# Transformer layer: banded and latent attention, then a gated convolutional MLP

A Trainium2 kernel in Tile, and a series of changes to it. Each change is traced through the code, then its result is given.

The kernel computes one layer over 1024 tokens of width 1024: modulation, two attention branches, an output projection and a gated MLP with a convolution. Most matrix products split each operand into a high and a low part and accumulate three matmuls per pair in PSUM. Projection work is written as generators that `fill_step` takes from the head of `fillers`, between the score and value steps of the attention units. Scratch tiles come from tagged pools such as `R`, `A`, `sq`, `mm` and `T`, each with a fixed number of slots that a tile keeps until its last read or write. Data dependences are tracked between engines, and `issue_after` adds an order on one engine where the code asks for it.

## The kernel

This version passes the check below. Parts that the changes do not touch are left out, as marked.

~~~python
import contextlib
import math
from contextlib import ExitStack
import numpy as np
import concourse.bacc as bacc
import concourse.bass as bass
import concourse.tile as tile
from concourse import mybir
from concourse.bass_utils import run_bass_kernel_spmd
from concourse.masks import make_identity
F32 = mybir.dt.float32
F32R = mybir.dt.float32r
F16 = mybir.dt.float16
BF16 = mybir.dt.bfloat16
I32 = mybir.dt.int32
AF = mybir.ActivationFunctionType
ALU = mybir.AluOpType
AX = mybir.AxisListType
PSUM = bass.MemoryType.PSUM
MUL, ADD, SUB, MIN, MAX = ALU.mult, ALU.add, ALU.subtract, ALU.min, ALU.max
P = 128
D = 1024
S = 1024
NT = S // P
ND = D // P
FF = 2816
NF = FF // P
EPS = 1e-6
BIG = 1e30
MASK = 2.0 ** 100
QR, KVR, ROPE, NOPE, VD = 256, 128, 32, 64, 64
QK = NOPE + ROPE
HD = 64
NM = QR + KVR + ROPE
GRP = 2
GSTEP, LAG = 2, 4
NPRE = 10
DEPTH = 3
OFF_S, OFF_P, OFF_V = 400, 200, 200
P_BUFS, HL_BUFS, TB = 3, 4, 1
MODE_C = "1111"
MODE_M = "1111"
PSCALE, VSCALE = 2.0 ** 15, 2.0 ** 14
R_CA, R_MLA = 1.9, 0.5
C_C, C_GA, C_GM, C_B, C_GQL, C_GKL = 0, 8, 16, 24, 72, 74
C_CAQ, C_CAK, C_MQ, C_MK = 75, 76, 77, 78
C_INV, C_RQ, C_RK = 79, 95, 127
C_RB = 159
C_CV = 167
NC_PACK = C_CV + 44 * 4
TWO_PI = 2.0 * math.pi
MAGIC = 12582912.0
def _grid(x, q):
    return round(x / q) * q
def layer_kernel(ctx, tc, I, out):
    nc = tc.nc
    pe, act, dve, pool, sp = nc.tensor, nc.scalar, nc.vector, nc.gpsimd, nc.sync
    def f32(ap):
        return ap.bitcast(F32)
    def scale_pool(o, i, s):
        pool.tensor_scalar(o, i, s, 1.0, op0=MUL, op1=MUL)
    def hi_of(eng, o, i):
        if eng == "a":
            act.activation(o, i, AF.Copy)
        elif eng == "p":
            pool.tensor_scalar(o, i, 1.0, 0.0, op0=MUL, op1=ADD)
        else:
            dve.tensor_copy(o, i)
    def lo_of(eng, o, i, hi):
        (pool if eng == "p" else dve).tensor_tensor(o, i, f32(hi), op=SUB)
    cst = ctx.enter_context(tc.tile_pool(name="cst", bufs=1))
    dram = ctx.enter_context(tc.tile_pool(name="dram", bufs=1, space=bass.MemoryType.DRAM))
    oT_d = dram.tile([ND, P, S], F32, name="oT_d")
    part_d = dram.tile([NT, P, D], F32, name="part_d")
    ga_d = dram.tile([P, D], F32, name="ga_d")
    x1_d = dram.tile([NT, P, D], F32, name="x1_d")
    g_d = dram.tile([7, NF // 2, P, 512], F32, name="g_d")
    pk = cst.tile([P, C_CV], F32, name="pk")
    sp.dma_start(pk[:], I["pack"][:, :C_CV])
    pos_i = cst.tile([P, NT], I32, name="pos_i")
    ident = cst.tile([P, P], F32, name="ident")
    make_identity(nc, ident)
    ones = cst.tile([P, P], F32, name="ones")
    pool.memset(ones[:], 1.0)
    nhalf = cst.tile([P, 1], F32, name="nhalf")
    pool.memset(nhalf[:], -0.5)
    modT = cst.tile([P, 4, ND], F32, name="modT")
    cs = cst.tile([P, ND], F32, name="cs")
    act.activation(cs[:], pk[:, C_C:C_C + ND], AF.Silu)
    gk_ca = cst.tile([P, 1], F32, name="gk_ca")
    dve.scalar_tensor_tensor(gk_ca[:], pk[:, C_CAQ:C_CAQ + 1], -(HD ** -0.5),
                             pk[:, C_CAK:C_CAK + 1], op0=MUL, op1=MUL)
    gk_m = cst.tile([P, 1], F32, name="gk_m")
# ... lines 94 to 97 left out
    def rsqrt_mean(r, ss, n, cols=None):
        sc = ss if cols is None else ss[:, cols]
        pool.tensor_scalar(sc, sc, 1.0 / n, EPS, op0=MUL, op1=ADD)
        anchor["r"] = pool.tensor_tensor(r, ss, nhalf[:].to_broadcast(list(r.shape)), op=ALU.pow).ins
    right = tc.tile_pool(name="hw", bufs=1, side="right")
    hw = right.__enter__()
    att_pg = tc.tile_pool(name="apg", bufs=1, side="left")
    apg = att_pg.__enter__()
    tabq = apg.tile([P, NT, 64], F32, name="tabq")
    tabk = apg.tile([P, NT, 64], F32, name="tabk")
    kr = apg.tile([P, NT, ROPE], F32, name="kr")
    ssr = cst.tile([P, NT], F32, name="ssr")
    psA = tc.tile_pool(name="psA", bufs=1, space=PSUM)
    ps = psA.__enter__()
    startp = tc.tile_pool(name="start", bufs=1, side="left")
    st = startp.__enter__()
    def rtile(name, shape=(P, 512), dt=F32):
        return apg.tile(list(shape), dt, name=name, tag="R", bufs=4)
    def qtile(name):
        return apg.tile([P, 512], F32, name=name, tag="sq", bufs=2)
    def atile(name):
        return apg.tile([P, 512], F32, name=name, tag="A", bufs=4)
    def pgtile(shape, dt, name):
        return apg.tile(shape, dt, name=name, tag="pg", bufs=6)
    def gemm3(pt, pairs, start=True, stop=True):
        n = len(pairs)
        for i, (sh, sl, mh, ml) in enumerate(pairs):
            pe.matmul(pt, sh, mh, start=(start and i == 0), stop=False)
            pe.matmul(pt, sh, ml, start=False, stop=False)
            last = pe.matmul(pt, sl, mh, start=False, stop=(stop and i == n - 1))
        anchor["pe"] = last.ins
    trail = []
    def gemm3_f(pt, pairs, step=GSTEP):
        n, w = len(pairs), pt.shape[-1]
        for i0 in range(0, n, step):
            part = pairs[i0:i0 + step]
            if len(trail) > LAG:
                with tc.issue_after(trail[-1 - LAG]):
                    gemm3(pt, part, i0 == 0, i0 + step >= n)
            else:
                gemm3(pt, part, i0 == 0, i0 + step >= n)
            yield 3 * len(part) * max(107, w / 2.4 + 2.5)
    def load_w(*a, **k):
        tiles = []
        for _ in load_steps(tiles, *a, **k):
            pass
        return tiles
    def load_steps(tiles, name, src, ncol, he="a", ssw=None):
        for k in range(ND):
            if ncol <= 256:
                w = hw.tile([P, 2, 256], F32R, name=f"{name}s{k}", tag="ws", bufs=16)
                hi, lo = w[:, 0, :ncol], w[:, 1, :ncol]
            else:
                wh = hw.tile([P, 512], F32R, name=f"{name}h{k}", tag="ws", bufs=16)
                wl = hw.tile([P, 512], F32R, name=f"{name}l{k}", tag="ws", bufs=16)
                hi, lo = wh[:, :ncol], wl[:, :ncol]
            for c0 in range(0, ncol, 256):
                c = slice(c0, min(c0 + 256, ncol))
                raw = hw.tile([P, 256], F32, name=f"{name}r{k}_{c0}", tag="wr", bufs=3)
# ... lines 157 to 161 left out
                hi_of(he, hi[:, c], rw)
                lo_of("p", lo[:, c], rw, hi[:, c])
            tiles.append((hi, lo))
            yield
    sp.dma_start(pos_i[:], I["pos"])
    wada = {}
    def load_ada(dd, c):
        w = st.tile([P, 2, 512], F32, name=f"adaw_{dd}_{c}", tag="wa", bufs=5)
        anchor["ada"] = sp.dma_start(w[:], I["w_ada_a"][dd][:, 2 * c:2 * c + 2]).ins
        wada[dd, c] = w
# ... lines 172 to 174 left out
    ssx = cst.tile([P, NT], F32, name="ssx")
    rx = cst.tile([P, NT], F32, name="rx")
    for t in range(NT):
        xt = pgtile([P, D], F32, f"x{t}") if t < 4 else st.tile([P, D], F32, name=f"x{t}", tag="x", bufs=4)
        sp.dma_start(xt[:], I["x"][t * P:(t + 1) * P, :])
        xs.append(xt)
    for t in range(NT):
        xt = xs[t]
        junk = st.tile([P, D], mybir.dt.bfloat16, name=f"xj{t}", tag="hv", bufs=2)
# ... lines 184 to 186 left out
    def mod_transpose(src, k, h, row, pspool, psum_tag, pb, hpool, tag, tmp, nbuf, veng, leng):
        pt = pspool.tile([P, 512], F32, name=f"ht_ps{row}_{k}_{h}", tag=psum_tag, bufs=pb)
        for j in range(4):
            pe.transpose(pt[:, j * P:(j + 1) * P], src(j), ident[:])
        pg = hpool.tile([P, 2, 512], F32R, name=f"hT{row}_{k}_{h}", tag=tag, bufs=nbuf)
        a, b = modT[:, row, k:k + 1], modT[:, row + 1, k:k + 1]
        anchor["act"] = act.activation(pg[:, 0], pt[:], AF.Identity, scale=a, bias=b).ins
        v = tmp.tile([P, 512], F32, name=f"hv{row}_{k}_{h}", tag="hv", bufs=2)
# ... lines 195 to 203 left out
    qk0 = [ps.tile([P, 1024], F32, name=f"qk0_{i}", tag="S", bufs=2) for i in range(2)]
    accs = {}
    ssw0 = cst.tile([P, ND], F32, name="ssw0")
    wv0, wv0r = [], []
    def wv0_load():
        with tc.issue_after(anchor["ada"]):
            for k in range(ND):
                r = st.tile([P, 256], F32, name=f"wv0_r{k}", tag="wvr", bufs=8)
                anchor["sp"] = sp.dma_start(r[:], I["w_v"][0][:, k, :]).ins
                wv0r.append(r)
    def wv0_split(k):
        w = hw.tile([P, 2, 256], F32R, name=f"wv0_s{k}", tag="ws", bufs=16)
        junk = st.tile([P, 512], F32, name=f"wv0_j{k}", tag="wvj", bufs=1)
        with tc.issue_after(anchor["lov"]), tc.issue_after(anchor["lop"]):
            hi_of("v", w[:, 0], wv0r[k][:])
            lo_of("p", w[:, 1], wv0r[k][:], w[:, 0])
            dve.tensor_tensor_reduce(junk[:, :256], wv0r[k][:], wv0r[k][:], 1.0, 0.0, MUL, ADD,
                                     accum_out=ssw0[:, k:k + 1])
        wv0.append((w[:, 0], w[:, 1]))
    def ada_pair(dd):
        acc = rtile(f"adacc_{dd}")
        for k in range(ND):
            w = wada[dd, k // 2][:, k % 2]
# ... lines 227 to 232 left out
    for d in range(ND):
# ... lines 234 to 240 left out
        pt = ps.tile([P, 512], F32, name=f"p_ada{d}", tag="mm", bufs=2)
        for i in range(2):
            c0 = half * 256 + i * P
            pe.matmul(pt[:, i:i + 1], accs[dd][:, c0:c0 + P], ones[:, 0:1], start=True, stop=True)
        tmp = cst.tile([P, 1], F32, name=f"adat{d}", tag="adat", bufs=2)
        dve.tensor_scalar(tmp[:], pt[:, 0:1], pk[:, C_B + 8 + d:C_B + 9 + d], 1.0, op0=ADD, op1=ADD)
# ... lines 247 to 260 left out
    att = tc.tile_pool(name="att", bufs=1, side="left", reuse_waits="tile")
    at = att.__enter__()
    vscale = {}
    def pow2_scale(nm, ssw, b2, n, fac):
        t = cst.tile([P, 3, ND], F32, name=f"vs{nm}")
        dve.tensor_tensor(t[:, 0, :n], ssw, b2, op=MUL)
        pt = ps.tile([P, 512], F32, name=f"vsp{nm}", tag="mm", bufs=2)
        pe.matmul(pt[:, :n], ones[:], t[:, 0, :n], start=True, stop=True)
        dve.tensor_reduce(t[:, 1, 0:1], pt[:, :n], axis=AX.X, op=ADD)
        dve.tensor_scalar(t[:, 1, 0:1], t[:, 1, 0:1], fac, 1e-30, op0=MUL, op1=ADD)
        pool.tensor_tensor(t[:, 1, 1:2], t[:, 1, 0:1], nhalf[:], op=ALU.pow)
        ab = cst.tile([P, 2], F32, name=f"vab{nm}")
# ... lines 273 to 279 left out
    hb = cst.tile([P, ND], F32, name="hb")
    dve.tensor_tensor(hb[:], modT[:, 1, :], modT[:, 1, :], op=MUL)
    hb2 = cst.tile([P, ND], F32, name="hb2")
    dve.tensor_tensor(hb2[:], modT[:, 0, :], modT[:, 0, :], op=MUL)
    dve.scalar_tensor_tensor(hb[:], hb[:], 1.0 / D, hb2[:], op0=MUL, op1=ADD)
    gb2 = cst.tile([P, 1], F32, name="gb2")
    dve.tensor_tensor(gb2[:], pk[:, C_GKL:C_GKL + 1], pk[:, C_GKL:C_GKL + 1], op=MUL)
    def qk_norm(src_psum, nm, qn, j0, eng=pool):
        raw = rtile(f"raw{nm}")
        act.activation(raw[:], src_psum, AF.Copy)
        sq = qtile(f"sq{nm}")
        anchor["act"] = act.activation(sq[:], raw[:], AF.Square).ins
        ss = cst.tile([P, 8], F32, name=f"ss{nm}", tag="ss", bufs=4)
        r = cst.tile([P, 8], F32, name=f"r{nm}", tag="rr", bufs=4)
# ... lines 294 to 298 left out
    def proj2(pt, t0, w, ncol):
        for i in range(2):
            h, j = divmod(t0 + i, 4)
            sl = slice(j * P, (j + 1) * P)
            yield from gemm3_f(pt[:, i * ncol:(i + 1) * ncol],
                               [(hT[k, h][:, 0, sl], hT[k, h][:, 1, sl]) + w[k] for k in range(ND)])
    qns, vts = {}, {}
    ahead = {}
    def coming(key):
        if key not in ahead:
# ... lines 309 to 313 left out
            else:
                ssw = cst.tile([P, ND], F32, name=f"ssw{key[1]}")
# ... lines 316 to 318 left out
    def one_ahead(key):
        g, tiles, _ = coming(key)
        if len(tiles) < (4 if key == "m" else ND):
            with tc.issue_after(anchor["act"]):
                next(g)
    def weights(key):
        g, tiles, ssw = coming(key)
        with tc.issue_after(anchor["act"]):
            for _ in g:
                pass
        return tiles, ssw
    def f_qk(p):
# ... lines 331 to 334 left out
        for t in range(0, NT, 2):
            pt = ps.tile([P, 512], F32, name=f"ipq{p}_{t}", tag="mm", bufs=2)
            yield from proj2(pt, t, w, 256)
            qk_norm(pt[:], f"{p}_{t}", qns[p, t // 4], t % 4)
    def f_v(pp):
        w, ssw = weights(f"v{pp}") if pp else (wv0, ssw0)
        for t in range(0, NT, 2):
            h, j = divmod(t, 4)
            if t == 0:
                for i in range(2):
                    vts[2 * pp + i] = apg.tile([P, NT, 2, 2, 64], F16, name=f"v{2 * pp + i}", tag="v16", bufs=3)
            pt = ps.tile([P, 512], F32, name=f"ipv{pp}_{t}", tag="mm", bufs=2)
# ... lines 347 to 360 left out
    ex = cst.tile([P, 1], F32, name="ex")
    with tc.issue_after(anchor["act"]):
        act.activation(ex[:], nhalf[:], AF.Exp)
    def f_ada():
        steps = [(m, n, k) for m in (2, 3, 4) for n in range(2) for k in range(ND)]
        wt = {}
        def load(i):
            if i < len(steps):
                m, n, k = steps[i]
                wt[i] = atile(f"aw{m}_{n}_{k}")
                c0 = m * D + n * 512
                with tc.issue_after(anchor["sp"]):
                    sp.dma_start(wt[i][:], I["w_ada"][k * P:(k + 1) * P, c0:c0 + 512])
# ... lines 374 to 377 left out
        for i, (m, n, k) in enumerate(steps):
            if k == 0:
                acc = atile(f"aacc{m}_{n}")
            load(i + 2)
            with tc.issue_after(anchor["dve"]):
# ... lines 383 to 390 left out
            pt = ps.tile([P, 512], F32, name=f"p_ada{m}_{n}", tag="mm", bufs=2)
# ... lines 392 to 396 left out
            else:
                for j in range(4):
                    pe.matmul(pt[:, j:j + 1], acc[:, j * P:(j + 1) * P], ones[:, 0:1], start=True, stop=True)
                act.activation(modT[:, 3 if m == 3 else 2, 4 * n:4 * n + 4], pt[:, 0:4], AF.Copy)
            yield 0
# ... lines 402 to 405 left out
    def gate_bcast(pt, acc, c0, w, alloc):
        br = alloc(f"brow{c0}")
        sp.dma_start(br[0:1, :w], I["b_ada"][:, c0:c0 + w])
        dve.tensor_tensor(acc[0:1, :w], acc[0:1, :w], br[0:1, :w], op=ADD)
        pe.matmul(pt, ones[:], acc[:, :w], start=True, stop=True)
    latT, lat = {}, {}
    def rope_apply(o, x, tab, t, nh, tmp, eng=pool):
        a = tmp[:, 0:nh * 32].rearrange("p (a b) -> p a b", a=nh)
        b = tmp[:, nh * 32:2 * nh * 32].rearrange("p (a b) -> p a b", a=nh)
        ct = tab[:, t:t + 1, 0:32].to_broadcast([P, nh, 32])
        sn = tab[:, t:t + 1, 32:64].to_broadcast([P, nh, 32])
        eng.tensor_tensor(a, x, ct, op=MUL)
        eng.tensor_tensor(b, x, sn, op=MUL)
        eng.tensor_tensor(o[:, :, 0:16], a[:, :, 0:16], b[:, :, 16:32], op=SUB)
        eng.tensor_tensor(o[:, :, 16:32], a[:, :, 16:32], b[:, :, 0:16], op=ADD)
    def f_m():
# ... lines 422 to 424 left out
        for t in range(NT):
            h, j = divmod(t, 4)
            sl = slice(j * P, (j + 1) * P)
            pt = ps.tile([P, 512], F32, name=f"mp_{t}", tag="mm", bufs=2)
            yield from gemm3_f(pt[:, :NM], [(hT[k, h][:, 0, sl], hT[k, h][:, 1, sl]) + w[k] for k in range(ND)])
            raw = atile(f"lat_{t}") if h else rtile(f"lat_{t}")
            act.activation(raw[:, :NM], pt[:, :NM], AF.Copy)
            sq = qtile(f"msq_{t}")
            ss = cst.tile([P, 2], F32, name=f"mss_{t}", tag="ss", bufs=4)
            r = cst.tile([P, 2], F32, name=f"mr_{t}", tag="rr", bufs=4)
# ... lines 435 to 443 left out
            if t == 5:
                up_raw(0, rtile)
            if t == 3:
                yield from lat_pages(0)
    def lat_pages(h):
        for b in range(3):
            ptt = ps.tile([P, 512], F32, name=f"lt_ps{h}_{b}", tag="T", bufs=TB)
            for jj in range(4):
                pe.transpose(ptt[:, jj * P:(jj + 1) * P], lat[4 * h + jj][:, b * P:(b + 1) * P], ident[:])
            pg = pgtile([P, 2, 512], F32R, f"latT{h}_{b}")
            gain = pk[:, C_GQL + b:C_GQL + b + 1]
            act.activation(pg[:, 0], ptt[:], AF.Copy, scale=gain)
            dve.scalar_tensor_tensor(pg[:, 1], ptt[:], gain, f32(pg[:, 0]), op0=MUL, op1=SUB)
            latT[b, h] = pg
            yield 436
    def rope_tables():
        cnt = [0]
        buf = [pgtile([P, 8, NT, 16], F32, f"rt{i}") for i in range(2)]
        def T():
            n = cnt[0] % 10
            cnt[0] += 1
            return buf[n // 8][:, n % 8]
        keep = (buf[1][:, 6], buf[1][:, 7])
        def rnd(src, q, o=None):
            o = T() if o is None else o
            dve.tensor_scalar(o, src, q, MAGIC, op0=MUL, op1=ADD)
            dve.tensor_scalar(o, o, MAGIC, None, op0=SUB)
            return o
        def fma(n, c, b):
            o = T()
            dve.scalar_tensor_tensor(o, n, c, b, op0=MUL, op1=ADD)
            return o
# ... lines 476 to 485 left out
        pf = cst.tile([P, NT], F32, name="pf")
# ... lines 487 to 528 left out
    G = {}
    def g4(shape, dt, name):
        return G["4"].tile(shape, dt, name=name, tag="G4", bufs=8)
    def g3(shape, dt, name):
        return G["3"].tile(shape, dt, name=name, tag="G3", bufs=16)
    mq, mk, mv = {}, {}, {}
    upraw, wo_n0, oca_in = {}, [], {}
    def up_raw(gr, alloc):
        rs = [alloc(f"wqr{gr}_{k}") for k in range(2)] + [alloc(f"wkr{gr}")]
        for k in range(2):
            sp.dma_start(rs[k][:], I["w_qu"][gr][:, k, :])
        sp.dma_start(rs[2][:], I["w_kvu"][gr])
        upraw[gr] = rs
    def up_scale(gr):
        raw = upraw[gr][2]
        ssw = cst.tile([P, 1], F32, name=f"sswm{gr}")
        junk = qtile(f"wkj{gr}")
        act.activation(junk[:, 0:256].rearrange("p (a b) -> p a b", a=4),
                       raw[:].rearrange("p (a b) -> p a b", a=4)[:, :, NOPE:], AF.Square, accum_out=ssw[:])
        vscale["m", gr] = pow2_scale(f"m{gr}", ssw[:], gb2[:], 1, float(KVR))
    def f_up(gr):
        if gr == 0:
            right.__exit__(None, None, None)
            for i in "4v3":
                G["cm" + i] = tc.tile_pool(name="gp" + i, bufs=1, side="right", reuse_waits="tile")
                G[i] = G["cm" + i].__enter__()
        wq = []
        for k in range(2):
# ... lines 557 to 559 left out
            with tc.issue_after(anchor["r"]):
                lo_of("p" if gr else "v", w[:, 1], raw[:], w[:, 0])
            wq.append(w)
        raw = upraw[gr][2]
        wk = g4([P, 2, 512], F32R, f"wk{gr}")
        hi_of("a", wk[:, 0], raw[:])
        with tc.issue_after(anchor["r"]):
            lo_of("p" if gr else "v", wk[:, 1], raw[:], wk[:, 0])
        if gr == 0:
            up_scale(gr)
            second = lat_pages(1)
        sc = vscale["m", gr][0]
        for t in range(NT):
            h, j = divmod(t, 4)
            sl = slice(j * P, (j + 1) * P)
            if gr == 0 and t == NT - 3:
                up_raw(1, atile)
                up_scale(1)
            if gr == 1 and 2 <= t < 6:
                wo_n0.extend(load_wo(2 + t, 0, "a", "r", 1))
# ... lines 580 to 582 left out
            if t % 2 == 0:
                mq[gr, t // 2] = g3([P, 2, 4, QK], F32, f"qn{gr}_{t}")
                mk[gr, t // 2] = g3([P, 2, 4, QK], F32, f"kn{gr}_{t}")
                mv[gr, t // 2] = G["v"].tile([P, 2, 4, 2, 64], F16, name=f"vt{gr}_{t}", tag="Gv", bufs=8)
            pt = ps.tile([P, 512], F32, name=f"qu{gr}_{t}", tag="mm", bufs=2)
            yield from gemm3_f(pt[:], [(latT[k, h][:, 0, sl], latT[k, h][:, 1, sl], wq[k][:, 0], wq[k][:, 1])
                                for k in range(2)])
            rq = rtile(f"uqr{gr}_{t}")
            act.activation(rq[:], pt[:], AF.Copy)
            rq4 = rq[:].rearrange("p (a b) -> p a b", a=4)
            sq = qtile(f"usq{gr}_{t}")
            act.activation(sq[:, :384].rearrange("p (a b) -> p a b", a=4), rq4[:, :, :QK], AF.Square)
            ss = cst.tile([P, 8], F32, name=f"uss{gr}_{t}", tag="ss", bufs=4)
            r = cst.tile([P, 8], F32, name=f"ur{gr}_{t}", tag="rr", bufs=4)
# ... lines 597 to 600 left out
            pt = ps.tile([P, 512], F32, name=f"ku{gr}_{t}", tag="mm", bufs=2)
            yield from gemm3_f(pt[:], [(latT[2, h][:, 0, sl], latT[2, h][:, 1, sl], wk[:, 0], wk[:, 1])])
            if gr == 0 and t < 3:
                with tc.issue_after(anchor["pe"]):
                    c = next(second)
                yield c
            p4 = pt[:].rearrange("p (a b) -> p a b", a=4)
            raw = rtile(f"kraw{gr}_{t}", (P, 516))
            r3 = raw[:, :256].rearrange("p (a b) -> p a b", a=4)
            act.activation(r3, p4[:, :, 0:NOPE], AF.Copy)
# ... lines 611 to 624 left out
    def load_wo(k0, n, he, le, nk=4):
        ws = []
        for k in range(k0, k0 + nk):
            raw = atile(f"wor{k}_{n}")
            sl = slice(n * 512, (n + 1) * 512)
            sp.dma_start(raw[:], I["w_out"][k * P:(k + 1) * P, sl])
            w = g4([P, 2, 512], F32R, f"wo{k}_{n}")
            hi_of(he, w[:, 0], raw[:])
            with tc.issue_after(anchor["hll"]) if le == "v" else \
                    tc.issue_after(anchor["r"]) if le == "r" else contextlib.nullcontext():
                lo_of("p" if le == "r" else le, w[:, 1], raw[:], w[:, 0])
            ws.append(w)
        return ws
    def oca_fetch(t):
        oca_in[t] = rtile(f"cl{t}", (P, 4, P), F32R)
        sp.dma_start(f32(oca_in[t][:]), oT_d[4:8, :, t * P:(t + 1) * P].rearrange("k p t -> p k t"))
    def oca_split(t):
        lo, hi = oca_in[t], rtile(f"ch{t}", (P, 4, P), F32R)
        hi_of("a", hi[:], f32(lo[:]))
        lo_of("p", lo[:], f32(lo[:]), hi[:])
        oca_in[t] = hi, lo
    def f_oca():
        ws = [wo_n0, load_wo(4, 1, "a", "p")]
        for t in range(NT):
            if t + 1 < NT:
# ... lines 650 to 653 left out
            for n in range(2):
                pt = ps.tile([P, 512], F32, name=f"oc{t}_{n}", tag="mm", bufs=2)
# ... lines 656 to 659 left out
    qfix = [[at.tile([P, 512], F32R, name=f"qp{g}{o}") for o in range(2)] for g in range(2)]
    kfix = [at.tile([P, 2, 512], F32R, name=f"kp{n}") for n in range(3)]
    MROW = slice(QK, QK + NT)
    def mask_rows(page, g, second, value):
        v = page[MROW].rearrange("p (t h c) -> p t h c", t=4, h=2)
        pool.memset(f32(v[:, :, 1 - second]), 0.0)
        pool.tensor_scalar(v[:, :, second], ident[MROW, QK + 4 * g:QK + 4 * g + 4].unsqueeze(2).to_broadcast([NT, 4, 64]),
                           value, 0.0, op0=MUL, op1=ADD)
    def page_psum(src, name, rows, tag="T"):
        pt = ps.tile([P, 512], F32, name=f"{name}_ps", tag=tag, bufs=TB)
        with tc.issue_after(first[0]):
            for j in range(4):
                pe.transpose(pt[:rows, j * P:(j + 1) * P], src(j), ident[:])
        return pt
    masked = set()
# ... lines 675 to 708 left out
    class Unit:
        def __init__(u, nm, base, rows, pages, vst, g, band, bias, odd, dst_d, vs):
            u.nm, u.base, u.rows, u.pages, u.vst, u.g = nm, base, rows, pages, vst, g
            u.band, u.bias, u.odd, u.dst_d, u.vs = band, bias, odd, dst_d, vs
            u.pt = {}
        def scores(u, i):
# ... lines 715 to 719 left out
            rsum = cst.tile([P, 1], F32, name=f"rs{nm}", tag="rsum", bufs=4)
            ri = cst.tile([P, 1], F32, name=f"ri{nm}", tag="ri", bufs=4)
            with tc.high_priority(offset=OFF_S):
                s = ps.tile([P, 1024], F32, name=f"s{nm}", tag="S", bufs=2)
# ... lines 724 to 730 left out
                if u.band:
                    qh, ql = qpg
                    for x, a in enumerate((qh[u.odd], ql[u.odd])):
                        for c, ko, w, kh in segs:
                            last = pe.matmul(s[:, c:c + w], a[:, q], kpgs[kh][:, u.odd, ko:ko + w],
                                             start=(x == 0), stop=(x == 1))
                else:
                    for a in range(2):
                        for c, ko, w, kh in segs:
                            for b in range(2 - a):
                                rr = slice(0, QK if a or b else QK + NT)
                                last = pe.matmul(s[:, c:c + w], qpg[a][rr, q], kpgs[kh][rr, b, ko:ko + w],
                                                 start=(a == 0 and b == 0), stop=(a == 1))
                trail.append(last.ins)
                sv = s[:, c0:c0 + n]
                m = cst.tile([P, 1], F32, name=f"m{nm}", tag="m", bufs=4)
                if u.band:
# ... lines 748 to 750 left out
                    if n > 256:
                        m0 = cst.tile([P, 1], F32, name=f"m0{nm}", tag="m0", bufs=4)
# ... lines 753 to 766 left out
                if n <= 640:
                    pr = at.tile([P, 640], F32, name=f"P{nm}", tag="P", bufs=P_BUFS)
# ... lines 769 to 771 left out
            with tc.high_priority(offset=OFF_P):
# ... lines 773 to 776 left out
                else:
                    rp, post = cst.tile([P, 1], F32, name=f"rp{nm}", tag="rp", bufs=4), PSCALE
                    act.activation(rp[:], ri[:], AF.Copy, scale=PSCALE)
                for x, (p0, p1) in enumerate(pieces):
                    w = p1 - p0
                    cnt[0] += 1
                    if not u.band and cnt[0] % 4 == 0:
                        hl = apg.tile([P, 1024], F16, name=f"hl{nm}_{x}", tag="v16", bufs=3)
                    else:
                        hl = at.tile([P, 1280], F16, name=f"hl{nm}_{x}", tag="HL", bufs=HL_BUFS)
# ... lines 787 to 792 left out
                    else:
# ... lines 794 to 801 left out
                        else:
                            anchor["hll"] = low().ins
                    nb = 10 if u.band else 8
                    if i % 2 == 0:
                        pair[0] += 1
                        if u.band or pair[0] % 2:
                            tt = at.tile([P, 20, P], F16, name=f"PT{nm}_{x}", tag="PT", bufs=2)
                        else:
                            tt = apg.tile([P, 16, P], F16, name=f"PT{nm}_{x}", tag="v16", bufs=3)
# ... lines 811 to 817 left out
                    else:
                        with tc.issue_after(anchor["om"]) if u is units[-1] and i == 7 else contextlib.nullcontext():
                            anchor["sp"] = turn().ins
                    for j in range(w // P):
                        where.setdefault(lo + p0 // P + j, []).append((b0 + j, b0 + j + w // P, i % 2))
            return sum(3 * max(107, w / 2.4) for _, _, w, _ in segs)
        def values(u, i):
            if i % 4 == 1:
                u.pv = ps.tile([P, 512], F32, name=f"pv{u.nm}_{u.g}", tag="pv", bufs=1)
# ... lines 827 to 840 left out
            with tc.high_priority(offset=OFF_V):
                for x, (_, j, c, w, mov) in enumerate(todo):
                    dst = u.pv[:, c:c + w]
                    if w > P:
                        dst = dst.rearrange("p (a b) -> p a b", a=2)
                    last = pe.matmul(dst, u.vst(j), mov, start=(x == 0), stop=(x == len(todo) - 1),
                                     skip_group_check=True)
                trail.append(last.ins)
                if i % 4 == 3:
                    final = u is units[-1]
                    dst = rtile(f"o{u.nm}_{u.g}") if final else \
                        at.tile([P, 512], F32, name=f"o{u.nm}_{u.g}", tag="o", bufs=1)
# ... lines 853 to 861 left out
    qlow = [at.tile([P, 512], F32R, name=f"qlow{n}") for n in range(3)]
# ... lines 863 to 870 left out
    def load_bias(hd):
        b = apg.tile([P, 256], F32, name=f"bias{hd}", tag="bias", bufs=3)
        with tc.issue_after(anchor["sp"]):
            sp.dma_start(b[:], I["bias"][hd])
        biases[hd] = b
    def mask_bias(hd):
        b = biases[hd]
        dve.tensor_scalar(b[:], b[:], pk[:, C_RB + hd:C_RB + hd + 1], -1.0, op0=SUB, op1=MUL)
        dve.memset(b[0:64, 192:256], BIG)
# ... lines 880 to 902 left out
        def prep():
            q = qk_page(lambda j: mq[gr, (4 * g + j) // 2][:, j % 2, hh, :], f"mq{gr}{hh}_{g}", QK, g, g, None)
            k = qk_page(lambda j: mk[gr, (4 * g + j) // 2][:, j % 2, hh, :], f"mk{gr}{hh}_{g}", QK, g, 2 if g else hh % 2, gk_m[:QK])
            pages[gr, hh, g] = (q, k)
# ... lines 907 to 920 left out
    def fill_step():
        while fillers:
            key, gen = fillers[0]
            try:
                c = next(gen)
            except StopIteration:
                done.add(key)
# ... lines 928 to 933 left out
            if key == "qk1":
                if rope[0] is None:
                    rope[0] = rope_tables()
                with tc.issue_after(anchor["dve"]):
                    next(rope[0], None)
            if key not in ("v0", "up0", "up1", "oca"):
                nside[0] += c
                while nside[0] > 1700:
                    nside[0] -= 1700
                    next(side[0], None)
            return c
        return None
    def need(keys):
        for k in keys:
            while k not in done:
                fill_step()
                if not fillers:
                    break
    debt = [0.0]
    def pace(cost, ratio):
        debt[0] += cost * ratio
        while debt[0] > 0:
# ... lines 956 to 959 left out
            debt[0] -= c
    with tc.issue_after(anchor["pe"]):
        for _ in range(NPRE):
            fill_step()
    first = [anchor["pe"]]
    units = [ca_unit(p, g, o) for p in range(4) for g in range(2) for o in range(2)]
    units += [mla_unit(gr, hh, g) for gr in range(2) for hh in range(4) for g in range(2)]
# ... lines 967 to 987 left out
    for _ in side[0]:
        pass
    wo = [load_wo(0, n, "a", "v" if n else "p") for n in range(2)]
    G["cm3"].__exit__(None, None, None)
    G["cmv"].__exit__(None, None, None)
    mlp0 = tc.tile_pool(name="mlp0", bufs=1, side="right", reuse_waits="tile")
    mp = {"a": mlp0.__enter__()}
    MB = {"raw": 4, "w2": 2, "s": 7, "ws": 5, "c": 2, "u": 3}
    goo = tc.tile_pool(name="go", bufs=1, side="right", reuse_waits="tile")
    go = goo.__enter__()
    oh, ol, ox = {}, {}, {}
    def o_load(t):
        ol[t] = go.tile([P, 4, P], F32R, name=f"ol{t}", tag="ol", bufs=4)
        oh[t] = go.tile([P, 4, P], F32R, name=f"oh{t}", tag="oh", bufs=4)
        anchor["ol"] = sp.dma_start(f32(ol[t][:]), oT_d[0:4, :, t * P:(t + 1) * P].rearrange("k p t -> p k t")).ins
        hi_of("a", oh[t][:], f32(ol[t][:]))
        if t < 4:
            lo_of("p", ol[t][:], f32(ol[t][:]), oh[t][:])
        else:
            queue("pool", pool.tensor_tensor, ol[t][:], f32(ol[t][:]), f32(oh[t][:]), op=SUB)
    queued = {}
    def queue(eng, f, *a, **k):
        if eng in queued:
            with tc.issue_after(queued[eng]):
                r = f(*a, **k)
        else:
            r = f(*a, **k)
        queued[eng] = r.ins
    def dq_(f, *a, **k):
        queue("dve", f, *a, **k)
# ... lines 1018 to 1024 left out
    gbp = tc.tile_pool(name="gB", bufs=1, side="right", reuse_waits="tile")
    gb = gbp.__enter__()
    xpool = tc.tile_pool(name="xp", bufs=1, side="left", reuse_waits="tile")
    xp = xpool.__enter__()
    psB = tc.tile_pool(name="psB", bufs=1, space=PSUM, reuse_waits="tile")
    ps2 = psB.__enter__()
    gmbc = xp.tile([P, D], F32, name="gmbc")
    hpl = tc.tile_pool(name="h2p", bufs=1, side="left", reuse_waits="tile")
    h2p = hpl.__enter__()
    tbp = tc.tile_pool(name="tb", bufs=1, side="left", reuse_waits="tile")
    tb = tbp.__enter__()
    B, v0, hpools = {}, {}, {}
    def mod_T(k, h):
        pt = ps2.tile([P, 512], F32, name=f"ht_ps2_{k}_{h}", tag="hT", bufs=2)
        for j in range(4):
            anchor["tr"] = pe.transpose(pt[:, j * P:(j + 1) * P], xn2[4 * h + j][:, k * P:(k + 1) * P], ident[:]).ins
        v = tb.tile([P, 512], F32, name=f"hv2_{k}_{h}", tag="v", bufs=13)
        act.activation(v[:], pt[:], AF.Identity, scale=modT[:, 2, k:k + 1], bias=modT[:, 3, k:k + 1])
        return v
    def bpage(nm, k, v, le):
        pg = hpools[(nm, k)] if (nm, k) in hpools else h2p.tile([P, 2, 512], F32R, name=f"{nm}_{k}")
        hi_of("a", pg[:, 0], v[:])
        if le == "q":
            dq_(dve.tensor_tensor, pg[:, 1], v[:], f32(pg[:, 0]), op=SUB)
        else:
            lo_of(le, pg[:, 1], v[:], pg[:, 0])
        B[nm, k] = pg
    ss2 = cst.tile([P, NT], F32, name="ss2")
    r2 = cst.tile([P, NT], F32, name="r2")
    xn2 = {}
    cvp = xp.tile([P, NC_PACK - C_CV], F32, name="cvp")
    gabc = gb.tile([P, D], F32, name="gabc")
    def mt(tag, shape, name, dt=F32):
        return mp["a" if tag in ("raw", "w2", "ws") else "b"].tile(list(shape), dt, name=name, tag=tag, bufs=MB[tag])
    def split(src, nm, tag="ws", le="p"):
        w = mt(tag, [P, 2, 512], nm, F32R)
        hi_of("a", w[:, 0], src)
        if le == "d":
            dq_(dve.tensor_tensor, w[:, 1], src, f32(w[:, 0]), op=SUB)
        elif le == "q":
            queue("pool", pool.tensor_tensor, w[:, 1], src, f32(w[:, 0]), op=SUB)
        else:
            lo_of(le, w[:, 1], src, w[:, 0])
        return w
    def product(pt, w, b, add=False, ks=range(4), skip=False, late=False):
        skip = skip or add
        if late:
            for k in ks:
                for x in range(2):
                    pe.matmul(pt, w[:, 0, k * P:(k + 1) * P], B[b, k][:, x], start=(k == 0 and x == 0), stop=False)
            for k in ks:
                last = pe.matmul(pt, w[:, 1, k * P:(k + 1) * P], B[b, k][:, 0], start=False, stop=(k == 3))
            return last.ins
        for k in ks:
            sh, sl = w[:, 0, k * P:(k + 1) * P], w[:, 1, k * P:(k + 1) * P]
            pg = B[b, k]
            pe.matmul(pt, sh, pg[:, 0], start=(k == 0 and not add), stop=False, skip_group_check=skip)
            pe.matmul(pt, sh, pg[:, 1], start=False, stop=False, skip_group_check=skip)
            last = pe.matmul(pt, sl, pg[:, 0], start=False, stop=(k == 3), skip_group_check=skip)
        return last.ins
    def ff_raw(j):
# ... lines 1086 to 1092 left out
    def ff_load(j):
        raw = ff_raw(j)
        tag = "w2" if j else "ws"
        return raw, split(raw[0][:, :512], f"wa{j}", tag), split(raw[0][:, 512:], f"wb{j}", tag)
    def ff_sums(j, raw):
        a11, a12, a21, a22 = raw[0][:, :512], raw[0][:, 512:], raw[1][:, :512], raw[1][:, 512:]
        t3 = mt("s", [P, 512], f"ws3_{j}")
        dve.tensor_tensor(t3[:], a11, a21, op=SUB)
        w = [split(t3[:], f"wc{j}", le="v")]
        dve.tensor_tensor(a21, a21, a22, op=ADD)
        dve.tensor_tensor(a11, a21, a11, op=SUB)
        w.append(split(a11, f"wd_{j}", le="v"))
        w.append(split(a21, f"we{j}", le="v"))
        w.append(split(a22, f"wf{j}"))
        dve.tensor_tensor(a12, a12, a11, op=SUB)
        w.append(split(a12, f"wg{j}"))
        return w
    op_ = {t: gb.tile([P, D], F32, name=f"pa{t}", tag="pa", bufs=4) for t in range(4)}
    def x_load(t):
        if t > 3:
            op_[t] = gb.tile([P, D], F32, name=f"pa{t}", tag="pa", bufs=4)
        with contextlib.nullcontext() if t == 0 else tc.issue_after(anchor["wu"]):
            sp.dma_start(op_[t][:], part_d[t])
        if t == 0:
            sp.dma_start(gabc[:], ga_d[:])
        if t not in ox:
            ox[t] = tb.tile([P, D], F32, name=f"x1_{t}", tag="x1", bufs=8)
# ... lines 1120 to 1122 left out
    def norm(t):
        sq[t] = act.activation(op_[t][:], ox[t][:], AF.Square, accum_out=ss2[:, t:t + 1]).ins
        queue("pool", pool.tensor_scalar, ss2[:, t:t + 1], ss2[:, t:t + 1], 1.0 / D, EPS, op0=MUL, op1=ADD)
        queue("pool", pool.tensor_tensor, r2[:, t:t + 1], ss2[:, t:t + 1], nhalf[:], op=ALU.pow)
    def scale(t):
        xn2[t] = ox[t]
        dq_(dve.tensor_scalar, ox[t][:], ox[t][:], r2[:, t:t + 1], 1.0, op0=MUL, op1=MUL)
    def first_page(k):
        with tc.issue_after(sq[5 + k // 4 + k // 6]):
            v0[k] = mod_T(k, 0)
            bpage("b11" if k < 4 else "b21", k % 4, v0[k], "q")
    ox[7] = tb.tile([P, D], F32, name="x1_7", tag="x1", bufs=8)
    s3 = gb.tile([P, 512], F32, name="ws3_1")
    for t in range(3):
        x_load(t)
    for t in range(NT):
        pt = ps2.tile([P, 1024], F32, name=f"op{t}", tag="op", bufs=3)
        for n in range(2):
            if t == NT - 1:
                with tc.issue_after(anchor["pe"]):
                    first_page(2 * n)
                    first_page(2 * n + 1)
            with tc.issue_after(anchor["tr"]) if t == NT - 1 else contextlib.nullcontext():
                gemm3(pt[:, n * 512:(n + 1) * 512],
                      [(oh[t][:, k], ol[t][:, k], wo[n][k][:, 0], wo[n][k][:, 1]) for k in range(4)])
# ... lines 1148 to 1161 left out
        if t == 0:
            raw0 = ff_raw(0)
            sp.dma_start(cvp[:], I["pack"][:, C_CV:])
            wa0 = split(raw0[0][:, :512], "wa0", le="q")
            wb0 = split(raw0[0][:, 512:], "wb0", le="q")
        elif t == 1:
# ... lines 1168 to 1188 left out
    bp2 = tc.tile_pool(name="bp2", bufs=1, side="right", reuse_waits="tile")
    bp2_ = bp2.__enter__()
    for nm in ("t3", "t2", "t1", "t4", "b22"):
        for k in range(4):
            al = g4 if nm in ("t3", "t2") else lambda sh, dt, n: bp2_.tile(sh, dt, name=n)
            hpools[nm, k] = al([P, 2, 512], F32R, f"{nm}_{k}")
    cps = [ps2.tile([P, 1024], F32, name=f"c0_{q}", tag="op", bufs=3) for q in "gv"]
# ... lines 1196 to 1199 left out
    for k in range(4):
        hpools["b12", k] = tb.tile([P, 2, 512], F32R, name=f"b12_{k}", tag="x1", bufs=8)
# ... lines 1202 to 1226 left out
    mlp = tc.tile_pool(name="mlp", bufs=1, side="right", reuse_waits="tile")
# ... lines 1228 to 1233 left out
    psC = tc.tile_pool(name="psC", bufs=1, space=PSUM, reuse_waits="tile")
    ps3 = psC.__enter__()
    def bank(tag, name, n=1):
        return ps3.tile([P, n * 512], F32, name=name, tag=tag, bufs=2 if tag == "p1" else 1)
# ... lines 1238 to 1263 left out
    def conv(c, ch):
        cv = 4 * ch
        u = u0[ch] if ch in u0 else mt("u", [P, S], f"u{ch}")
        act.activation(u[:], c, AF.Identity, scale=cvp[:, cv + 2:cv + 3], bias=cvp[:, cv + 3:cv + 4])
        dve.scalar_tensor_tensor(u[:, 1:], c[:, :S - 1], cvp[:, cv + 1:cv + 2], u[:, 1:], op0=MUL, op1=ADD)
        dve.scalar_tensor_tensor(u[:, 2:], c[:, :S - 2], cvp[:, cv:cv + 1], u[:, 2:], op0=MUL, op1=ADD)
        return u
    us = []
    NK = NF // 2
# ... lines 1273 to 1275 left out
    def sptile(nm):
        nsp[0] += 1
        if nsp[0] <= 8 or nsp[0] % 5:
            return E["p"].tile([P, 2, 2, 512], F32R, name=nm, tag="sp", bufs=4)
        return E["dl"].tile([P, 2, 2, 512], F32R, name=nm, tag="sq", bufs=1)
# ... lines 1281 to 1288 left out
    def wsrc(i, q):
        kb, n = 2 * i + q // 2, q % 2
        return I["w_down"][kb * P:(kb + 1) * P, n * 512:(n + 1) * 512]
    def early():
        hpl.__exit__(None, None, None)
        E["cm"] = tc.tile_pool(name="de", bufs=1, side="left", reuse_waits="tile")
# ... lines 1295 to 1300 left out
    def keep(kind, n, i, src):
        dst = g_d[kind:kind + n, i].rearrange("k p c -> p k c")
        sp.dma_start(dst, src.rearrange("p (k c) -> p k c", k=n))
# ... lines 1304 to 1380 left out
    dlp = tc.tile_pool(name="dl", bufs=1, side="left", reuse_waits="tile")
    E["dl"] = dl = dlp.__enter__()
    drp = tc.tile_pool(name="dr", bufs=1, side="right", reuse_waits="tile")
    dr = drp.__enter__()
    psD = tc.tile_pool(name="psD", bufs=1, space=PSUM, reuse_waits="tile")
    ps4 = psD.__enter__()
    R = [None] * 4 + [dr.tile([P, 5, 512], F32, name=f"dnr{i}") for i in range(4, NK)]
    R[3] = dr.tile([P, 5, 512], F32, name="dnr3")
    R[:3] = [dl.tile([P, 5, 512], F32, name=f"dnr{i}") for i in range(3)]
    tail = {}
    def inorder(eng, f, *a, **k):
        if eng in tail:
            with tc.issue_after(tail[eng]):
                r = f(*a, **k)
        else:
            r = f(*a, **k)
        tail[eng] = r.ins
# ... lines 1398 to 1400 left out
    def two(n, name):
        banks[n] = ps4.tile([P, 2, 512], F32, name=name, tag=n, bufs=1)
    for n in ("B0", "B1", "A0", "A1"):
        two(n, f"dn{n}_0")
    def load(o, i):
        inorder("sp", sp.dma_start, o, i)
    def wload(i, b, q):
        load(R[i][:, b], wsrc(i, q))
    def gload(i, kind):
        load(R[i][:, 4], g_d[kind, i])
    def mm3(bk, t, w, start, stop, add):
        pt = banks[f"{bk}{t // 2}"][:, t % 2]
        sh, sl = w[:, 0, 1, t * P:(t + 1) * P], w[:, 1, 1, t * P:(t + 1) * P]
        pe.matmul(pt, sh, w[:, 0, 0], start=start, stop=False, skip_group_check=add)
        pe.matmul(pt, sh, w[:, 1, 0], start=False, stop=False, skip_group_check=add)
        pe.matmul(pt, sl, w[:, 0, 0], start=False, stop=stop, skip_group_check=add)
# ... lines 1417 to 1447 left out
    def tt(o, a, b, op):
        inorder("dve", dve.tensor_tensor, o, a, b, op=op)
    def quad(nm):
        return dl.tile([P, 4, 512], F32, name=nm, tag=nm, bufs=1)
    def pair(nm):
        return dl.tile([P, 2, 512], F32, name=nm, tag="o", bufs=4)
    p1s, wq_, u2 = quad("p1s"), quad("w5"), quad("u2")
    def gm_of(n):
        return gmbc[:, n * 512:(n + 1) * 512].unsqueeze(1).to_broadcast([P, 2, 512])
    def ext(o, a, bk, x):
        return lambda: tt(o[:, 2 * x:2 * x + 2], a[:, 2 * x:2 * x + 2], banks[f"{bk}{x}"][:], ADD)
    def rows(t0, n, d):
        return d[t0:t0 + 2, :, n * 512:(n + 1) * 512].rearrange("t p c -> p t c")
# ... lines 1461 to 1464 left out
        def mul():
            xt.append(pair(f"xo{h}{n}{x}"))
            load(xt[0][:], rows(t0, n, x1_d))
            tt(o, src, gm_of(n), MUL)
        def add():
            tt(o, o, xt[0][:], ADD)
            if store:
                sp.dma_start(rows(t0, n, out_v), o)
        return [mul, add]
    def sl2(q, x):
        return q[:, 2 * x:2 * x + 2]
# ... lines 1476 to 1489 left out
    def copy_p1():
        for x in range(2):
            act.activation(sl2(p1s, x), banks[f"A{x}"][:], AF.Copy)
# ... lines 1493 to 1505 left out
    for t in range(4):
        o = dl.tile([P, 512], F32, name=f"oe{t}", tag="oe", bufs=3)
# ... lines 1508 to 1515 left out
def _inputs(a):
    f = lambda n: np.ascontiguousarray(a[n][0])
    def cols(v):
        return np.ascontiguousarray(v.reshape(-1, P).T)
    def pad(v):
        o = np.zeros((P, 1), v.dtype)
        o[:v.shape[0], 0] = v
        return o
    def rep(v):
        return np.broadcast_to(v[None, :], (P, v.shape[0]))
# ... lines 1526 to 1532 left out
    pack = np.concatenate([
        cols(a["c"][0]), cols(f("g_attn_norm")), cols(f("g_mlp_norm")), cols(f("b_ada")),
        cols(f("g_q_latent")), cols(f("g_kv_latent")),
        np.tile(f("g_ca_q"), 2)[:, None], np.tile(f("g_ca_k"), 2)[:, None],
# ... lines 1537 to 1561 left out
def build(arrays):
    nc = bacc.Bacc("TRN2", target_bir_lowering=False, num_devices=1, dynamic_dma_scratch_size=1024)
    I = {k: nc.dram_tensor(k, v.shape, mybir.dt.from_np(v.dtype), kind="ExternalInput").ap()
         for k, v in arrays.items()}
    out = nc.dram_tensor("out_0_dram", (S, D), F32, kind="ExternalOutput").ap()
# ... lines 1567 to 1569 left out
def kernel(x, c, positions, w_ada, b_ada, g_attn_norm, w_in, g_q_latent, g_kv_latent, w_q_up, w_kv_up,
           g_mla_q, g_mla_k, g_ca_q, g_ca_k, rel_bias, w_out, g_mlp_norm, w_up, conv_w, conv_b, w_down):
    arrays = _inputs({k: np.asarray(v) for k, v in locals().items()})
    nc = build(arrays)
    r = run_bass_kernel_spmd(nc, [arrays], core_ids=[0])
    return r.results[0]["out_0_dram"].reshape(1, S, D)
~~~

## The check

Each version is built for the chip and then run in the instruction-level simulator with its race detector on. The run must end, and the outputs must be finite and agree with the reference within bounds. A version can fail by a data race (a PSUM bank conflict among them), a semaphore race, a deadlock, NaN or inf, wrong values, a read of memory that it has not written, or a refusal by the build. The simulator fills memory that was never written with NaN and refuses most reads of bytes that still belong to an earlier tile. Tile gives a tile its slot at its first write; tiles of one tag take their slots in the order in which the code first writes them, while other ready work may be reordered; a deadlock over slots is found when the kernel is built.

## Change 1, to the kernel above

~~~diff
--- before.py
+++ after.py
@@ -427,7 +427,7 @@
             sl = slice(j * P, (j + 1) * P)
             pt = ps.tile([P, 512], F32, name=f"mp_{t}", tag="mm", bufs=2)
             yield from gemm3_f(pt[:, :NM], [(hT[k, h][:, 0, sl], hT[k, h][:, 1, sl]) + w[k] for k in range(ND)])
-            raw = atile(f"lat_{t}") if h else rtile(f"lat_{t}")
+            raw = rtile(f"lat_{t}")
             act.activation(raw[:, :NM], pt[:, :NM], AF.Copy)
             sq = qtile(f"msq_{t}")
             ss = cst.tile([P, 2], F32, name=f"mss_{t}", tag="ss", bufs=4)
~~~

The change allocates all eight `lat_{t}` tiles with `rtile`, where the last four came from `atile` before. Two things are to be checked: whether the four slots of tag `R` can serve `lat_4` to `lat_7` and the three tiles of `up_raw(0, rtile)` until `lat_pages(1)` has read the former, and whether `lat_pages(0)` releases `lat_0` to `lat_3` without waiting on a later `R` tile.

Tag `R` has `bufs=4`, and `up_raw(0, rtile)` runs at `t == 5`. Once `lat_0` to `lat_3` are gone, the first writes therefore come as `lat_4`, `lat_5`, `wqr0_0`, `wqr0_1`, `wkr0`, `lat_6`, `lat_7`. The first four fill the tag. `wqr0_0` and `wqr0_1` are read only by `hi_of` and `lo_of` at the top of `f_up(0)`, so both are released, and `wkr0` and `lat_6` take their slots.

`lat_7` now needs a slot from `lat_4`, `lat_5`, `lat_6` or `wkr0`. The three `lat` tiles are last read by page `b = 2` of `lat_pages(1)`. With `TB` of 1, page 0 must be drained first, and its fourth transpose reads `lat_7`. `wkr0` is last read by `up_scale(0)`, which writes `wkj0` in tag `sq` behind `msq_7`, the tile for the squares of `lat_7`. All four holders wait on `lat_7`.

`lat_pages(0)` is stepped at `t == 3` and reads only `lat_0` to `lat_3`, so the second place holds. The circle at `lat_7` remains.

Verdict: it deadlocks.

Result: the version deadlocked.

~~~text
DeadlockException: Deadlock detected!
Tile wor5_0_5142 (needed by I-5143, InstDMACopy from kernel.py::630) is waiting for a slot of tag 'A' of pool 'apg' (bufs=4); all of that tag's slots are held by wkr1_4789, wor4_0_5085, wqr1_0_4787, wqr1_1_4788.
Tile lat_7_4505 (needed by I-4506, InstActivation from kernel.py::431) is waiting for a slot of tag 'R' of pool 'apg' (bufs=4); all of that tag's slots are held by lat_4_4242, lat_5_4340, lat_6_4422, wkr0_4359.
If the tiles on a line above must be live at the same time, raise bufs= for their tag or give some of them another tag.
  line 1573, in kernel: nc = build(arrays)
  line 1567, in build: with tile.TileContext(nc, schedule_with_timeline_sim=True) as tc, ExitStack() as ctx:
~~~

## Change 2, to the kernel above

~~~diff
--- before.py
+++ after.py
@@ -427,7 +427,7 @@
             sl = slice(j * P, (j + 1) * P)
             pt = ps.tile([P, 512], F32, name=f"mp_{t}", tag="mm", bufs=2)
             yield from gemm3_f(pt[:, :NM], [(hT[k, h][:, 0, sl], hT[k, h][:, 1, sl]) + w[k] for k in range(ND)])
-            raw = atile(f"lat_{t}") if h else rtile(f"lat_{t}")
+            raw = rtile(f"lat_{t}")
             act.activation(raw[:, :NM], pt[:, :NM], AF.Copy)
             sq = qtile(f"msq_{t}")
             ss = cst.tile([P, 2], F32, name=f"mss_{t}", tag="ss", bufs=4)
@@ -442,7 +442,7 @@
             rope_apply(kr[:, t:t + 1, :], raw[:, QR + KVR:NM].unsqueeze(1), tabk, t, 1, raw[:, NM:NM + 64])
             lat[t] = raw
             if t == 5:
-                up_raw(0, rtile)
+                up_raw(0, atile)
             if t == 3:
                 yield from lat_pages(0)
     def lat_pages(h):
@@ -557,14 +557,12 @@
             raw = upraw[gr][k]
             w = g4([P, 2, 512], F32R, f"wq{gr}_{k}")
             hi_of("a", w[:, 0], raw[:])
-            with tc.issue_after(anchor["r"]):
-                lo_of("p" if gr else "v", w[:, 1], raw[:], w[:, 0])
+            lo_of("p" if gr else "v", w[:, 1], raw[:], w[:, 0])
             wq.append(w)
         raw = upraw[gr][2]
         wk = g4([P, 2, 512], F32R, f"wk{gr}")
         hi_of("a", wk[:, 0], raw[:])
-        with tc.issue_after(anchor["r"]):
-            lo_of("p" if gr else "v", wk[:, 1], raw[:], wk[:, 0])
+        lo_of("p" if gr else "v", wk[:, 1], raw[:], wk[:, 0])
         if gr == 0:
             up_scale(gr)
             second = lat_pages(1)
@@ -576,7 +574,7 @@
                 up_raw(1, atile)
                 up_scale(1)
             if gr == 1 and 2 <= t < 6:
-                wo_n0.extend(load_wo(2 + t, 0, "a", "r", 1))
+                wo_n0.extend(load_wo(2 + t, 0, "a", "p", 1))
             if gr == 1 and t == NT - 1:
                 oca_fetch(0)
                 oca_split(0)
@@ -601,9 +599,7 @@
             pt = ps.tile([P, 512], F32, name=f"ku{gr}_{t}", tag="mm", bufs=2)
             yield from gemm3_f(pt[:], [(latT[2, h][:, 0, sl], latT[2, h][:, 1, sl], wk[:, 0], wk[:, 1])])
             if gr == 0 and t < 3:
-                with tc.issue_after(anchor["pe"]):
-                    c = next(second)
-                yield c
+                yield next(second)
             p4 = pt[:].rearrange("p (a b) -> p a b", a=4)
             raw = rtile(f"kraw{gr}_{t}", (P, 516))
             r3 = raw[:, :256].rearrange("p (a b) -> p a b", a=4)
~~~

The change moves `lat_4` to `lat_7` to tag `R` and `up_raw(0)` to tag `A`, and drops the `issue_after` blocks around the low halves in `f_up`, the `wo_n0` low halves and `next(second)`. Two things are to be checked: whether `lat_pages(1)` can release `lat_4` to `lat_7` without waiting on `uqr0_0`, and whether tag `A` holds `upraw[0]` until its last read.

After `lat_pages(0)` has read `lat_0` to `lat_3`, `lat_4` to `lat_7` take all four slots of `R`, and `uqr0_0` comes next in that tag. So `qu0_0` and `ku0_0` may sit undrained in both `mm` slots. The three pages are traced by `yield next(second)` at `t` of 0, 1 and 2. Their transposes read only `lat` tiles and `ident`. They share one `T` slot, which each page's own `act.activation` and `dve.scalar_tensor_tensor` drain. No page carries an edge to a `ku0` matmul, so all three can go ahead, the four slots return, and `uqr0_0` and `kraw0_0` follow.

Tag `A` gives `upraw[0]` three of its four slots. The readers are `hi_of`, `lo_of` and `up_scale(0)`. `lat_7` has its `R` slot, so `msq_7` precedes `wkj0` in `sq` without a block. `up_raw(1, atile)` comes at `t == NT - 3` and takes only free slots. The low halves depend on `raw` and `w[:, 0]` alone, and both dependences are tracked. Both places hold.

Verdict: it passes the check.

Result: the version passed the check.

## Change 3, to the kernel above

~~~diff
--- before.py
+++ after.py
@@ -557,14 +557,12 @@
             raw = upraw[gr][k]
             w = g4([P, 2, 512], F32R, f"wq{gr}_{k}")
             hi_of("a", w[:, 0], raw[:])
-            with tc.issue_after(anchor["r"]):
-                lo_of("p" if gr else "v", w[:, 1], raw[:], w[:, 0])
+            lo_of("p" if gr else "v", w[:, 1], raw[:], w[:, 0])
             wq.append(w)
         raw = upraw[gr][2]
         wk = g4([P, 2, 512], F32R, f"wk{gr}")
         hi_of("a", wk[:, 0], raw[:])
-        with tc.issue_after(anchor["r"]):
-            lo_of("p" if gr else "v", wk[:, 1], raw[:], wk[:, 0])
+        lo_of("p" if gr else "v", wk[:, 1], raw[:], wk[:, 0])
         if gr == 0:
             up_scale(gr)
             second = lat_pages(1)
@@ -630,9 +628,8 @@
             sp.dma_start(raw[:], I["w_out"][k * P:(k + 1) * P, sl])
             w = g4([P, 2, 512], F32R, f"wo{k}_{n}")
             hi_of(he, w[:, 0], raw[:])
-            with tc.issue_after(anchor["hll"]) if le == "v" else \
-                    tc.issue_after(anchor["r"]) if le == "r" else contextlib.nullcontext():
-                lo_of("p" if le == "r" else le, w[:, 1], raw[:], w[:, 0])
+            with tc.issue_after(anchor["hll"]) if le == "v" else contextlib.nullcontext():
+                lo_of(le, w[:, 1], raw[:], w[:, 0])
             ws.append(w)
         return ws
     def oca_fetch(t):
~~~

The change removes the `issue_after(anchor["r"])` ordering from the low halves in `f_up` and `load_wo`, and passes `le` straight to `lo_of`. Two things are to be checked: whether the `"r"` that `f_up` still passes to `load_wo` selects an engine that computes the low half correctly, and whether the low halves of `wq` and `wk` need no order beyond their data dependences.

`f_up` still calls `load_wo(2 + t, 0, "a", "r", 1)`, and `le` now reaches `lo_of` as `"r"`. There the test is `pool if eng == "p" else dve`, so `"r"` selects `dve`. The instruction is the same `tensor_tensor(o, i, f32(hi), op=SUB)` on three SBUF operands that all start at partition 0. The Trainium skill's page on VectorE gives it FP32 compute, and `load_wo(0, n, "a", "v" if n else "p")` already sends this subtraction there for `n` of 1. The value is the intended low half.

For `wq` and `wk`, `lo_of` reads `raw`, filled by a DMA, and `w[:, 0]` or `wk[:, 0]`, written by `hi_of("a", ...)`. The matmuls in `gemm3_f` read what it writes. These are tracked dependences. `anchor["r"]` is a `pool` instruction: at `gr` 0 the low half runs on `dve`, where that block adds no edge, and at `gr` 1 it only fixed an issue order on `pool`. That instruction writes a reciprocal root which no low half reads. Removing the edge takes away an order and adds none, so no slot circle can arise from it.

Verdict: it passes the check.

Result: the version passed the check.

## Change 4, to the kernel above

~~~diff
--- before.py
+++ after.py
@@ -442,7 +442,7 @@
             rope_apply(kr[:, t:t + 1, :], raw[:, QR + KVR:NM].unsqueeze(1), tabk, t, 1, raw[:, NM:NM + 64])
             lat[t] = raw
             if t == 5:
-                up_raw(0, rtile)
+                up_raw(0, atile)
             if t == 3:
                 yield from lat_pages(0)
     def lat_pages(h):
~~~

The change takes the three raw weight tiles of `up_raw(0)` from `atile` instead of `rtile`. Two things are to be checked: whether the readers of `upraw[0]` in `f_up` finish without waiting on the tiles of `up_raw(1, atile)`, and whether the four slots of tag `A` can serve `lat_4` to `lat_7` and those three tiles in first-write order before `lat_pages(1)` runs.

The readers of `upraw[0]` are `hi_of` and `lo_of` at the top of `f_up(0)` and the Square in `up_scale(0)`. `up_raw(1, atile)` is called later, at `t == NT - 3`, and its tiles come after these in tag `A`. No reader waits on them, so the first place holds.

`atile` has `bufs=4`, and `lat_4` to `lat_7` already use it. The call at `t == 5` makes the first-write order `lat_4`, `lat_5`, `wqr0_0`, `wqr0_1`, `wkr0`, `lat_6`, `lat_7`. `wqr0_0` and `wqr0_1` are split into `wq` and released, which lets in `wkr0` and `lat_6`. The slots are then `lat_4`, `lat_5`, `lat_6` and `wkr0`, and `lat_7` waits.

Page 0 of `lat_pages(1)` transposes all of `lat_4` to `lat_7` into the one `T` slot, so without `lat_7` it is never drained, and page 2, the last reader of `lat_4` to `lat_6`, never starts. `wkr0` waits for `up_scale(0)`, whose `wkj0` follows `msq_7` in tag `sq`. `msq_7` holds the squares of `lat_7`. Every slot waits for the tile that needs one.

Verdict: it deadlocks.

Result: the version deadlocked.

~~~text
DeadlockException: Deadlock detected!
Tile lat_7_4505 (needed by I-4506, InstActivation from kernel.py::431) is waiting for a slot of tag 'A' of pool 'apg' (bufs=4); all of that tag's slots are held by lat_4_4242, lat_5_4340, lat_6_4422, wkr0_4359.
If the tiles on a line above must be live at the same time, raise bufs= for their tag or give some of them another tag.
  line 1573, in kernel: nc = build(arrays)
  line 1567, in build: with tile.TileContext(nc, schedule_with_timeline_sim=True) as tc, ExitStack() as ctx:
~~~

## Change 5, on top of change 3

~~~diff
--- before.py
+++ after.py
@@ -427,7 +427,7 @@
             sl = slice(j * P, (j + 1) * P)
             pt = ps.tile([P, 512], F32, name=f"mp_{t}", tag="mm", bufs=2)
             yield from gemm3_f(pt[:, :NM], [(hT[k, h][:, 0, sl], hT[k, h][:, 1, sl]) + w[k] for k in range(ND)])
-            raw = atile(f"lat_{t}") if h else rtile(f"lat_{t}")
+            raw = rtile(f"lat_{t}")
             act.activation(raw[:, :NM], pt[:, :NM], AF.Copy)
             sq = qtile(f"msq_{t}")
             ss = cst.tile([P, 2], F32, name=f"mss_{t}", tag="ss", bufs=4)
@@ -442,7 +442,7 @@
             rope_apply(kr[:, t:t + 1, :], raw[:, QR + KVR:NM].unsqueeze(1), tabk, t, 1, raw[:, NM:NM + 64])
             lat[t] = raw
             if t == 5:
-                up_raw(0, rtile)
+                up_raw(0, atile)
             if t == 3:
                 yield from lat_pages(0)
     def lat_pages(h):
@@ -574,7 +574,7 @@
                 up_raw(1, atile)
                 up_scale(1)
             if gr == 1 and 2 <= t < 6:
-                wo_n0.extend(load_wo(2 + t, 0, "a", "r", 1))
+                wo_n0.extend(load_wo(2 + t, 0, "a", "p", 1))
             if gr == 1 and t == NT - 1:
                 oca_fetch(0)
                 oca_split(0)
~~~

The change puts every `lat_{t}` in tag `R`, takes the tiles of `up_raw(0)` from `atile`, and passes `"p"` to `load_wo` for `wo_n0`. Two things are to be checked: whether tag `A` holds `upraw[0]` until its last read, and whether `lat_pages(1)`, stepped under `issue_after(anchor["pe"])`, can release `lat_4` to `lat_7` without waiting on work that needs `uqr0_0`.

In tag `A` the tiles of `up_raw(0, atile)` take three of four slots, with no `lat` tile beside them. Their readers stand at the top of `f_up(0)`, and `up_raw(1, atile)` at `t == NT - 3` can only take free slots. `"p"` sends the `wo_n0` low halves to `pool`. The first place holds.

`lat_4` to `lat_7` fill all four slots of `R`, and `uqr0_0` is next in that tag. It is the tile into which `act.activation(rq[:], pt[:], AF.Copy)` drains `qu0_0`. `ku0_0` is drained into `kraw0_0`, which follows `uqr0_0` in `R`. So `qu0_0` and `ku0_0` keep both slots of `mm`, and `qu0_1` waits, with `ku0_1` behind it.

Page 0 is issued after the last matmul of `ku0_0`, which has run. Page 1 is traced at `t` of 1, when `anchor["pe"]` is the last matmul of `ku0_1`, so its transposes cannot issue. Page 2, the last read of `lat_4` to `lat_7`, comes later still. `uqr0_0` waits for page 2, page 2 for `ku0_1`, `ku0_1` for an `mm` slot, and that slot for `uqr0_0`.

Verdict: it deadlocks.

Result: the version deadlocked.

~~~text
DeadlockException: Deadlock detected!
Tile uqr0_0_4584 (needed by I-4585, InstActivation from kernel.py::589) is waiting for a slot of tag 'R' of pool 'apg' (bufs=4); all of that tag's slots are held by lat_4_4242, lat_5_4340, lat_6_4422, lat_7_4505.
Tile qu0_1_4617 (needed by I-4618, InstMatmult from kernel.py::125) is waiting for a slot of tag 'mm' of pool 'psA' (bufs=2); all of that tag's slots are held by ku0_0_4593, qu0_0_4561.
Tile wo6_0_5181 (needed by I-5182, InstActivation from kernel.py::64) is waiting for a slot of tag 'G4' of pool 'gp4' (bufs=8); all of that tag's slots are held by wk0_4538, wk1_4915, wo4_0_5087, wo5_0_5144, wq0_0_4532, wq0_1_4535, wq1_0_4909, wq1_1_4912.
[cut]
~~~

## Change 6, on top of change 3

~~~diff
--- before.py
+++ after.py
@@ -442,7 +442,7 @@
             rope_apply(kr[:, t:t + 1, :], raw[:, QR + KVR:NM].unsqueeze(1), tabk, t, 1, raw[:, NM:NM + 64])
             lat[t] = raw
             if t == 5:
-                up_raw(0, rtile)
+                up_raw(0, atile)
             if t == 3:
                 yield from lat_pages(0)
     def lat_pages(h):
@@ -574,7 +574,7 @@
                 up_raw(1, atile)
                 up_scale(1)
             if gr == 1 and 2 <= t < 6:
-                wo_n0.extend(load_wo(2 + t, 0, "a", "r", 1))
+                wo_n0.extend(load_wo(2 + t, 0, "a", "p", 1))
             if gr == 1 and t == NT - 1:
                 oca_fetch(0)
                 oca_split(0)
~~~

The change takes the tiles of `up_raw(0)` from `atile` and has `load_wo` compute the low halves of `wo_n0` on `pool`. Two things are to be checked: whether tag `A` can give slots to `lat_4`, `lat_5`, the three raw tiles, `lat_6` and `lat_7` in that order before `lat_pages(1)` reads, and whether the low halves of `wo_n0` are written before `f_oca` multiplies by them.

Tag `A` has four slots. `f_m` takes them for `lat_4` and `lat_5`, and the call at `t == 5` then adds `wqr0_0`, `wqr0_1` and `wkr0` ahead of `lat_6` and `lat_7`. The first four tiles fill the tag. `f_up(0)` splits `wqr0_0` and `wqr0_1` into `wq`, and their two slots go to `wkr0` and `lat_6`, next in order. `lat_7` finds `lat_4`, `lat_5`, `lat_6` and `wkr0` in place.

None of them can leave. `lat_pages(1)` transposes `lat_4` to `lat_7` for each page, and the pages share one `T` slot. Page 0 lacks `lat_7`, so it is not drained, and page 2, which reads the other three last, cannot begin. `wkr0` still has to be read by `up_scale(0)` into `wkj0`. In tag `sq` that tile follows `msq_7`, which takes the squares of `lat_7`. The circle closes on `lat_7`, so the first place fails.

The second place is in order. `"p"` sends the subtraction to `pool`, and its write to `w[:, 1]` is a tracked dependence for any matmul that reads it. That does not free a slot of `A`.

Verdict: it deadlocks.

Result: the version deadlocked.

~~~text
DeadlockException: Deadlock detected!
Tile lat_7_4505 (needed by I-4506, InstActivation from kernel.py::431) is waiting for a slot of tag 'A' of pool 'apg' (bufs=4); all of that tag's slots are held by lat_4_4242, lat_5_4340, lat_6_4422, wkr0_4359.
If the tiles on a line above must be live at the same time, raise bufs= for their tag or give some of them another tag.
  line 1570, in kernel: nc = build(arrays)
  line 1564, in build: with tile.TileContext(nc, schedule_with_timeline_sim=True) as tc, ExitStack() as ctx:
~~~

## Change 7, to the kernel above

~~~diff
--- before.py
+++ after.py
@@ -576,7 +576,7 @@
                 up_raw(1, atile)
                 up_scale(1)
             if gr == 1 and 2 <= t < 6:
-                wo_n0.extend(load_wo(2 + t, 0, "a", "r", 1))
+                wo_n0.extend(load_wo(2 + t, 0, "a", "p", 1))
             if gr == 1 and t == NT - 1:
                 oca_fetch(0)
                 oca_split(0)
@@ -630,9 +630,8 @@
             sp.dma_start(raw[:], I["w_out"][k * P:(k + 1) * P, sl])
             w = g4([P, 2, 512], F32R, f"wo{k}_{n}")
             hi_of(he, w[:, 0], raw[:])
-            with tc.issue_after(anchor["hll"]) if le == "v" else \
-                    tc.issue_after(anchor["r"]) if le == "r" else contextlib.nullcontext():
-                lo_of("p" if le == "r" else le, w[:, 1], raw[:], w[:, 0])
+            with tc.issue_after(anchor["hll"]) if le == "v" else contextlib.nullcontext():
+                lo_of(le, w[:, 1], raw[:], w[:, 0])
             ws.append(w)
         return ws
     def oca_fetch(t):
~~~

The change replaces the `"r"` mode of `load_wo` with `"p"`, so the `wo_n0` low halves stay on `pool` without `issue_after(anchor["r"])`. Two things are to be checked: whether those low halves need no order beyond the data dependences on `raw` and `w[:, 0]`, and whether every remaining `load_wo` call passes a `le` that `lo_of` sends to the intended engine.

The `wo_n0` low half is `pool.tensor_tensor(o, i, f32(hi), op=SUB)` with `"r"` and with `"p"`, so the engine and the arithmetic stay. It reads `raw`, filled by `sp.dma_start`, and `w[:, 0]`, written on `act`. Both are tracked, and so is its own write to `w[:, 1]`. The instruction in `anchor["r"]` is the `ALU.pow` of `rsqrt_mean`, whose output no weight split reads, so the block only fixed an issue order on `pool`. Slots do not rest on it. In `A`, `wor5_0` follows `wqr1_0`, which is read at the top of `f_up(1)`. In `G4`, eight slots hold two `wq` and one `wk` per group plus `wo4_0` and `wo5_0`, and `wo6_0` takes a slot that `f_up(0)` has finished with.

The printed calls now pass `"p"` from `f_up`, `"p"` in `load_wo(4, 1, "a", "p")`, and `"v" if n else "p"` at the end. `lo_of` sends `"p"` to `pool` and `"v"` to `dve`, and `"v"` keeps its `anchor["hll"]` block. No printed caller passes `"r"`. Both places hold.

Verdict: it passes the check.

Result: the version passed the check.
